# A change to a kernel

A Trainium2 kernel in Tile for eight cores. Each change is traced through the code before it is run; then its result is given, and at the end why.

## The inputs

From the reference program:

~~~python
D_MODEL = 1024
BATCH = 1
SEQ = 256
DEPTH = 2
CHUNK = 64
N_A_LAYERS = DEPTH // 2
N_B_LAYERS = DEPTH - N_A_LAYERS
A_HEADS = 8
A_HEAD_DIM = D_MODEL // A_HEADS
B_HEADS = 16
B_HEAD_DIM = D_MODEL // B_HEADS
LEFT_CHUNKS = 8
BAND = (LEFT_CHUNKS + 1) * CHUNK
REL_MIN = -(CHUNK - 1)
REL_MAX = 256
N_REL = REL_MAX - REL_MIN + 1
ATTN_SCALE = B_HEAD_DIM ** -0.5
N_GROUPS = 4
EXPERTS_PER_GROUP = 8
N_EXPERTS = N_GROUPS * EXPERTS_PER_GROUP
TOP_K = 2
D_EXPERT = 512
MOE_BLOCK = 256
D_PLE = 256
EPS = 1e-6
NEG_INF = -1e30
kernel_name = "yoco_hgrn2_chunkattn_hiermoe"
_drawn_inputs = setup_float32
def setup_float32(seed: int = 0) -> dict:
    key = jax.random.key(0)
    ks = jax.random.split(key, 24)
    f32 = jnp.float32
    D, F, E, G = D_MODEL, D_EXPERT, N_EXPERTS, N_GROUPS
    def nrm(k, shape, scale):
        return jax.random.normal(k, shape, f32) * scale
    def gain(k, shape):
        return 1.0 + 0.05 * jax.random.normal(k, shape, f32)
    return {
        "x": nrm(ks[0], (BATCH, SEQ, D), 1.0),
        "p": nrm(ks[1], (DEPTH, BATCH, SEQ, D_PLE), 1.0),
        "a_w_in": nrm(ks[2], (N_A_LAYERS, D, 4 * D), D ** -0.5),
        "a_lb_logits": nrm(ks[3], (N_A_LAYERS + 1, D), 0.1),
        "a_out_norm": gain(ks[4], (N_A_LAYERS, D)),
        "a_w_o": nrm(ks[5], (N_A_LAYERS, D, D), D ** -0.5),
        "kv_norm": gain(ks[6], (D,)),
        "w_kv": nrm(ks[7], (D, 2 * D), D ** -0.5),
        "b_w_q": nrm(ks[8], (N_B_LAYERS, D, D), D ** -0.5),
        "b_rel_bias": nrm(ks[9], (N_B_LAYERS, B_HEADS, N_REL), 0.5),
        "b_w_o": nrm(ks[10], (N_B_LAYERS, D, D), D ** -0.5),
        "norm_mix": gain(ks[11], (DEPTH, D)),
        "norm_ffn": gain(ks[12], (DEPTH, D)),
        "norm_ple": gain(ks[13], (DEPTH, D)),
        "moe_w_group": nrm(ks[14], (DEPTH, D, G), D ** -0.5),
        "moe_b_group": nrm(ks[15], (DEPTH, G), 0.01),
        "moe_w_expert": nrm(ks[16], (DEPTH, D, E), D ** -0.5),
        "moe_b_expert": nrm(ks[17], (DEPTH, E), 0.01),
        "moe_w_gate": nrm(ks[18], (DEPTH, E, D, F), D ** -0.5),
        "moe_w_up": nrm(ks[19], (DEPTH, E, D, F), D ** -0.5),
        "moe_w_down": nrm(ks[20], (DEPTH, E, F, D), F ** -0.5),
        "ple_w_proj": nrm(ks[21], (DEPTH, D_PLE, D), D_PLE ** -0.5),
        "ple_w_gate": nrm(ks[22], (DEPTH, D, D), D ** -0.5),
        "final_norm": gain(ks[23], (D,)),
    }
def setup_float32(seed=0):
    import zlib
    import numpy as np
    out = dict(_drawn_inputs(seed))
    spreads = {}
    factors = {'kv_norm': 3.638, 'norm_ple': 3.227, 'moe_b_group': 8.0, 'moe_b_expert': 5.076}
    for name, (base, spread) in spreads.items():
        noise = np.random.default_rng([zlib.crc32(name.encode()), seed]).standard_normal(out[name].shape)
        drawn = base * np.exp(spread * noise) if base else spread * noise
        out[name] = __import__('jax').numpy.asarray(drawn.astype(out[name].dtype))
    for name, factor in factors.items():
        out[name] = (out[name] * factor).astype(out[name].dtype)
    return out
def setup_inputs():
    return {k: jnp.asarray(v).astype(jnp.bfloat16) for k, v in setup_float32(0).items()}
~~~

## The kernel

This version passes the check below. Parts that the changes do not touch are left out, as marked.

~~~python
from contextlib import ExitStack
import concourse.bass as bass
from concourse import mybir
AX8 = ("core_a", "core_b", "hbm")
BF = mybir.dt.bfloat16
HF = mybir.dt.float16
FR = mybir.dt.float32r
F32 = mybir.dt.float32
ALU = mybir.AluOpType
AF = mybir.ActivationFunctionType
X = mybir.AxisListType.X
GROUPS = [list(range(8))]
EPS = 1e-6
D = 1024
WBUFS = 15
SHARE = {
    "snd": "xs", "snd1": "xs", "rcv": "xn0", "rcv1": "xn0", "oQall": "hT0", "wp1": "junk",
    "wq1": "winf", "wk1": "winq", "wv1": "winv", "wg0": "wino", "wob": "woa",
    "p0": "sig", "p0T": "lnf", "pp0": "k0", "pp1": "gc", "x2Q": "eg", "jQa": "l2", "jQb": "l2",
    "eQ": "et", "x3Q": "so", "ep0": "rso", "x2T": "xT", "x3T": "xTa", "xTb": "xT", "qkv": "S",
    "x2b": "kt", "oQ": "at", "x2QT": "sq0", "xmy": "oT0", "tp0": "v0", "oT1": "ki", "kT": "qd",
    "esm": "eb", "wn": "hid", "oall": "xb",
}
FLIGHT = 3300.0
def input_shard_spec():
    return {
        "a_lb_logits": (None, AX8),
        "a_out_norm": (None, AX8),
        "a_w_o": (None, None, AX8),
        "b_w_q": (None, None, AX8),
        "b_w_o": (None, None, AX8),
        "b_rel_bias": (None, AX8, None),
        "moe_w_gate": (None, AX8, None, None),
        "moe_w_up": (None, AX8, None, None),
        "moe_w_down": (None, AX8, None, None),
    }
class K:
    def __init__(self, tc, ins, outs, es):
        self.tc, self.nc, self.ins, self.out = tc, tc.nc, ins, outs[0]
        self.cp = es.enter_context(tc.sbuf_pool(name="cp", bufs=1))
        self.wk = es.enter_context(tc.sbuf_pool(name="wk", bufs=1))
        self.wp = es.enter_context(tc.sbuf_pool(name="wp", bufs=WBUFS))
        self.ps = es.enter_context(tc.psum_pool(name="ps", bufs=4))
        self.ps2 = es.enter_context(tc.psum_pool(name="ps2", bufs=2))
        self.bulk = []
        self.cost = []
        self.n = 0
        self.n_x = 0
        self.tab = None
    def uid(self, s):
        self.n += 1
        return f"{s}_{self.n}"
    def c(self, shape, dt, name):
        return self.cp.tile(shape, dt, name=name, tag=SHARE.get(name, name))
    def p1(self, shape, dt=F32):
        return self.ps.tile(shape, dt, name=self.uid("p1"), tag="p1")
    def p2(self, shape, dt=F32):
        return self.ps2.tile(shape, dt, name=self.uid("p2"), tag="p2")
    def w(self, shape, dt, tag):
        return self.wk.tile(shape, dt, name=self.uid(tag), tag=SHARE.get(tag, tag))
    def load(self, out, in_):
        tc = self.tc
        d = self.nc.sync.dma_start(out=out, in_=in_)
        if self.bulk:
            tc.add_manual_dep(d.ins, self.bulk[-1].ins.name, mybir.DependencyInfo(mybir.DependencyClass.NoSync, mybir.DependencyReason.DATA), reason="order")
        n = 1
        for q in out.shape:
            n *= q
        run = out.shape[-1] * 2
        cost = max(n * 2 / 330.0 * (2 if run < 512 else 1), 60.0)
        fly = cost
        for k in range(len(self.bulk) - 1, -1, -1):
            fly += self.cost[k]
            if (fly > FLIGHT and len(self.bulk) - k >= 4) or len(self.bulk) - k >= 8:
                tc.add_manual_dep(d.ins, self.bulk[k].ins.name, mybir.DependencyInfo(mybir.DependencyClass.Sync, mybir.DependencyReason.DATA), reason="flight")
                break
        self.cost.append(cost)
        self.bulk.append(d)
        return d
    def mm(self, out, lhsT, rhs, start, stop, **kw):
        return self.nc.tensor.matmul(out, lhsT, rhs, start=start, stop=stop, **kw)
    def tr(self, out, in_):
        n = in_.shape[0]
        idn = self.ident if in_.dtype == BF else self.identh
        return self.nc.tensor.transpose(out, in_, idn[0:n, 0:n])
    def act(self, out, in_, func, **kw):
        a = self.nc.scalar.activation(out, in_, func, **kw)
        if self.tab is not None:
            self.order(self.tab, a)
        return a
    def order(self, a, b):
        self.tc.add_manual_dep(b.ins, a.ins.name, mybir.DependencyInfo(mybir.DependencyClass.NoSync, mybir.DependencyReason.DATA), reason="order")
    def table(self, name, after=None):
        t = self.nc.scalar.preload_act_table_set(name)
        if after is not None:
            self.order(after, t)
        self.tab = t
    def sigm(self, out, in_, scale):
        u = self.w([128, in_.shape[-1]], F32, "sgu%d" % in_.shape[-1])
        self.act(u[:], in_, AF.Exp, scale=scale)
        self.act(u[:], u[:], AF.Ln, bias=1.0)
        self.act(out, u[:], AF.Exp, scale=-1.0)
    def rsqrt(self, out, in_, n):
        t = self.w(list(in_.shape), F32, "rsq%d" % in_.shape[-1])
        self.act(t[:], in_, AF.Ln, scale=1.0 / n, bias=self.epst[0 : in_.shape[0], :])
        self.act(out, t[:], AF.Exp, scale=-0.5)
    def gather_all(self, dst, src, pat):
        with self.tc.collective(replica_groups=GROUPS, shared_outs=[dst], sems=1) as cc:
            (r,) = cc.sems
            inc = cc.remote_dma_broadcast_einops(dst, src, remote_sem=r, repeat=pat)
            cc.wait_inc(r, inc, acquire=[dst])
    def all_to_all(self, dst, src, pat):
        with self.tc.collective(replica_groups=GROUPS, shared_outs=[dst], sems=1) as cc:
            (r,) = cc.sems
            inc = cc.remote_dma_broadcast_einops(dst, src, remote_sem=r, rearrange=pat)
            cc.wait_inc(r, inc, acquire=[dst])
    def setup(self):
        nc, ins = self.nc, self.ins
# ... lines 119 to 121 left out
        pid = self.pid_sp
# ... lines 123 to 127 left out
        def row8(ap, r0, n):
            nc.scalar.dma_start(out=rows[r0 : r0 + n, :], in_=ap)
# ... lines 130 to 137 left out
        for j, nm in ((1, "f"), (0, "q"), (2, "v"), (3, "o")):
# ... lines 139 to 145 left out
        self.wr, self.rb = [], []
# ... lines 147 to 161 left out
        g.affine_select(out=ident[:], in_=ones[:], pattern=[[-1, 128]], compare_op=ALU.is_equal, fill=0.0, base=0, channel_multiplier=1)
        identh = self.identh = c([128, 128], HF, "identh")
        nc.vector.tensor_copy(identh[:], ident[:])
        jrev = self.jrev = c([128, 128], BF, "jrev")
        g.affine_select(out=jrev[:], in_=ones[:], pattern=[[1, 128]], compare_op=ALU.is_equal, fill=0.0, base=-127, channel_multiplier=1)
        ust = self.ust = c([128, 128], BF, "ust")
        g.affine_select(out=ust[:], in_=ones[:], pattern=[[1, 128]], compare_op=ALU.is_gt, fill=0.0, base=0, channel_multiplier=-1)
# ... lines 169 to 174 left out
        io = self.iota = c([128, 32], F32, "iota")
        g.iota(io[:], pattern=[[1, 32]], base=-1000, channel_multiplier=0, allow_small_or_imprecise_dtypes=True)
        ktz = self.ktz = c([128, 4, 128], HF, "ktz")
        nc.gpsimd.memset(ktz[:], 0.0)
        qz = self.qz = c([128, 2, 256], HF, "qz")
        nc.gpsimd.memset(qz[:], 0.0)
        E = self.E = c([128, 2, 32], HF, "E")
        nc.vector.memset(E[:], 0.0)
        e16 = c([128, 16], F32, "e16")
        nc.vector.tensor_reduce(e16[:], ident[:].rearrange("p (R a) -> p a R", a=16), axis=X, op=ALU.add)
        nc.vector.tensor_copy(E[:, 0, 0:16], e16[:])
        nc.vector.tensor_copy(E[:, 1, 16:32], e16[:])
# ... lines 187 to 192 left out
        vec = self.vec = c([128, 64], F32, "vec")
        nc.vector.tensor_copy(vec[:], pr[:])
        self.gmix = [vec[:, 0:8], vec[:, 8:16]]
        self.gffn = [vec[:, 16:24], vec[:, 24:32]]
        self.gple = [vec[:, 32:40], vec[:, 40:48]]
        self.gkv = vec[:, 48:56]
        self.onorm = vec[:, 56:57]
        lb = self.lb = c([128, 4], F32, "lb")
        t = c([128, 2], F32, "lbt")
        nc.vector.tensor_sub(t[:, 0:1], vec[:, 58:59], vec[:, 57:58])
        self.act(t[:, 1:2], t[:, 0:1], AF.Exp)
        self.act(t[:, 1:2], t[:, 1:2], AF.Ln, bias=1.0)
        self.act(lb[:, 0:1], t[:, 1:2], AF.Exp, scale=-1.0)
        nc.vector.tensor_sub(lb[:, 1:2], t[:, 0:1], t[:, 1:2])
    def fold(self, w, g, n):
        self.nc.gpsimd.tensor_tensor(w.bitcast(HF), w, g.unsqueeze(2).to_broadcast([128, 8, n]), op=ALU.mult)
    def moe_loads(self, l):
        ins = self.ins
        gt, dn = [], []
        for k in range(8):
            t = self.wp.tile([128, 4, 2, 512], BF, name=f"wg{l}_{k}", tag="w")
            for j, nm in enumerate(("moe_w_gate", "moe_w_up")):
                for h in range(2):
                    self.load(t[:, 2 * h : 2 * h + 2, j, :], ins[nm][l, 2 * h : 2 * h + 2, 128 * k : 128 * (k + 1), :].rearrange("e p f -> p e f"))
            gt.append(t)
        for f in range(4):
            t = self.wp.tile([128, 4, D], BF, name=f"wd{l}_{f}", tag="w")
            for e in range(4):
                self.load(t[:, e, :], ins["moe_w_down"][l, e, 128 * f : 128 * (f + 1), :])
            dn.append(t)
        return gt, dn
    def mid_loads(self):
        nc, ins, pid = self.nc, self.ins, self.pid_sp
        pk = lambda ap: ap.rearrange("(r p) c -> p r c", p=128)
        self.p0 = self.c([128, 2, 256], BF, "p0")
        self.load(self.p0[:], ins["p"][0, 0].rearrange("(i p) k -> p i k", p=128))
        self.wp0 = self.c([128, 2, 128], BF, "wp0")
        self.load(self.wp0[:], pk(ins["ple_w_proj"][0, :, bass.ds(pid * 128, 128)]))
        self.wg0 = self.c([128, 8, 128], BF, "wg0")
        self.load(self.wg0[:], pk(ins["ple_w_gate"][0, :, bass.ds(pid * 128, 128)]))
        self.wqkv = [self.c([128, 8, 128], BF, nm) for nm in ("wq1", "wk1", "wv1")]
        self.load(self.wqkv[0][:], pk(ins["b_w_q"][0]))
        self.load(self.wqkv[1][:], pk(ins["w_kv"][:, bass.ds(pid * 128, 128)]))
        self.load(self.wqkv[2][:], pk(ins["w_kv"][:, bass.ds(pid * 128 + D, 128)]))
        self.wob = self.c([128, 8, 128], BF, "wob")
        self.load(self.wob[:], pk(ins["b_w_o"][0]))
        self.H = []
        rb = ins["b_rel_bias"][0]
        for h in range(2):
            h0 = self.c([128, 128], BF, f"h0{h}")
            h1 = self.c([128, 128], BF, f"h1{h}")
            nc.vector.memset(h0[0:64, 0:64], -1e30)
            def win(start, np_, nt):
                a = rb[h, start : start + 1]
                return bass.AP(a.tensor, a.offset, [[1, np_], [1, nt]])
            self.load(h0[64:128, :], win(0, 64, 128))
            self.load(h0[0:64, 64:128], win(0, 64, 64))
            self.load(h1[:], win(64, 128, 128))
            nc.vector.tensor_scalar(h0[:], h0[:], 8.0, None, op0=ALU.mult)
            nc.vector.tensor_scalar(h1[:], h1[:], 8.0, None, op0=ALU.mult)
            self.H.append((h0, h1))
        self.pm = self.c([32, 256], BF, "pm")
        self.load(self.pm[:], ins["p"][1, 0, bass.ds(pid * 32, 32), :])
        self.fold(self.wg0[:], self.gple[0], 128)
        self.fold(self.wqkv[0][:], self.gmix[1], 128)
        self.fold(self.wqkv[1][:], self.gkv, 128)
        self.fold(self.wqkv[2][:], self.gkv, 128)
    def mid_pre(self):
        nc = self.nc
        pt = self.p1([128, 2, 256], BF)
        for i in range(2):
            for k in range(2):
                self.tr(pt[:, k, 128 * i : 128 * (i + 1)], self.p0[:, i, 128 * k : 128 * (k + 1)])
        p0T = self.c([128, 2, 256], HF, "p0T")
        nc.vector.tensor_copy(p0T[:], pt[:])
        pp = self.p1([128, 2, 128])
        for i in range(2):
            for k in range(2):
                self.mm(pp[:, i, :], p0T[:, k, 128 * i : 128 * (i + 1)], self.wp0[:, k, :], k == 0, k == 1)
        self.pp0 = self.c([128, 2, 128], F32, "pp0")
        nc.vector.tensor_copy(self.pp0[:], pp[:])
        pmt = self.p1([128, 2, 32], BF)
        for k in range(2):
            self.tr(pmt[:, k, :], self.pm[:, 128 * k : 128 * (k + 1)])
        self.pmT = self.c([128, 2, 32], HF, "pmT")
        nc.vector.tensor_copy(self.pmT[:], pmt[:])
    def tail_loads(self):
        ins, nc = self.ins, self.nc
        self.wg1 = []
        for hf in range(2):
            t = self.wp.tile([128, 4, D], BF, name=f"wg1_{hf}", tag="w")
            for q in range(4):
                r = 4 * hf + q
                self.load(t[:, q, :], ins["ple_w_gate"][1, 128 * r : 128 * (r + 1), :])
            self.wg1.append(t)
        self.wp1 = self.c([128, 2, D], BF, "wp1")
        self.load(self.wp1[:], ins["ple_w_proj"][1].rearrange("(k p) c -> p k c", p=128))
        self.fnQ = self.c([128, 256], BF, "fnQ")
        for j in range(4):
            nc.sync.dma_start(out=self.fnQ[32 * j : 32 * (j + 1), :], in_=ins["final_norm"][256 * j : 256 * (j + 1)].partition_broadcast(32))
    def tail_pre(self):
        pp = self.p1([128, 256])
        for k in range(2):
            for j in range(4):
                self.mm(pp[32 * j : 32 * (j + 1), :], self.pmT[:, k, :], self.wp1[:, k, 256 * j : 256 * (j + 1)], k == 0, k == 1)
        self.pp1 = self.c([128, 256], F32, "pp1")
        self.nc.vector.tensor_copy(self.pp1[:], pp[:])
    def hgrn(self):
# ... lines 301 to 306 left out
        rs = c([128, 2], F32, "rs0")
        self.rsqrt(rs[:], ss[:], D)
        xn = c([128, 2, D], HF, "xn0")
        hT = c([128, 8, 256], HF, "hT0")
# ... lines 311 to 319 left out
        wf, wq, wv, wo = self.win
        def projT(w):
            p = self.p1([128, 256])
            for r in range(8):
                self.mm(p[:], w[:, r, :], hT[:, r, :], r == 0, r == 7)
            return p
        pf = projT(wf)
        pq = projT(wq)
        pv = self.p1([128, 2, 128])
# ... lines 329 to 331 left out
        po = projT(wo)
# ... lines 333 to 337 left out
        l2 = c([128, 256], F32, "l2")
        self.act(l2[:], u[:], AF.Ln, bias=1.0)
        lnf = c([128, 256], F32, "lnf")
# ... lines 341 to 349 left out
        ki = c([128, 256], FR, "ki")
        self.act(ki[:], z[:], AF.Exp, scale=-1.0, bias=self.lb[:, 1:2])
        self.act(v[:], pv[:], AF.Copy)
        qd = c([128, 256], FR, "qd")
        nc.vector.tensor_tensor(qd[:], pq[:], eg[:].rearrange("p c t -> p (c t)"), op=ALU.mult)
        kt = c([128, 256], HF, "kt")
        nc.vector.tensor_tensor(kt[:].rearrange("p (c t) -> p c t", c=4), ki[:].bitcast(F32).rearrange("p (c t) -> p c t", c=4), eg[:, :, 63:64].to_broadcast([128, 4, 64]), op=ALU.mult)
        pk = self.p1([128, 2, 128], HF)
# ... lines 358 to 363 left out
        at = c([128, 2, 128], HF, "at")
# ... lines 365 to 371 left out
        S = c([128, 3, 128], F32, "S")
# ... lines 373 to 384 left out
        so = c([128, 256], F32, "so")
# ... lines 386 to 391 left out
        rso = c([128, 256], F32, "rso")
        self.rsqrt(rso[:], pss[:], 128)
        t1 = c([128, 256], F32, "t1")
        nc.vector.scalar_tensor_tensor(t1[:], pO[:], self.onorm, so[:], op0=ALU.mult, op1=ALU.mult)
        oT = c([128, 256], HF, "oT0")
# ... lines 397 to 400 left out
        self.xT = c([128, 256], F32, "xT")
        nc.vector.tensor_copy(self.xT[:], px[:])
        return oT
    def share_x(self, xT, name):
        nc, c = self.nc, self.c
        pay = c([128, 258], HF, "pay" + name)
        nc.scalar.activation(pay[:, 0:256], xT[:], AF.Copy)
        sq = self.w([128, 256], HF, "sqs")
        nc.vector.tensor_tensor(sq[:], xT[:], xT[:], op=ALU.mult)
        pp = self.p1([128, 2])
        for i in range(2):
            self.mm(pp[:, i : i + 1], sq[:, 128 * i : 128 * (i + 1)], self.ones[:, 0:1], True, True)
        nc.vector.tensor_copy(pay[:, 256:258].bitcast(BF), pp[:])
        xall = self.wk.tile([128, 8, 258], HF, name="xall" + name, tag="xall" + "ab"[self.n_x % 2])
        self.n_x += 1
        self.gather_all(xall[:], pay[:], "R p f -> S p R f")
        ss = c([128, 2], F32, "ssx" + name)
        nc.vector.tensor_reduce(ss[:], xall[:, :, 256:258].bitcast(BF).rearrange("p r i -> p i r"), axis=X, op=ALU.add)
        rs = c([128, 2], F32, "rsx" + name)
        self.rsqrt(rs[:], ss[:], D)
        return xall, rs
    def out_proj(self, oT, wo, xT, name):
        nc, c = self.nc, self.c
        oall = self.wk.tile([128, 8, 256], HF, name="oall" + name, tag="xb")
        self.gather_all(oall[:], oT[:], "R p f -> S p R f")
        p = self.p1([128, 256])
        for r in range(8):
            self.mm(p[:], wo[:, r, :], oall[:, r, :], r == 0, r == 7)
        xn = c([128, 256], F32, "xT" + name)
        nc.vector.tensor_tensor(xn[:], p[:], xT[:], op=ALU.add)
        return xn
    def moe(self, l, xall, rs, gt, dn):
        nc, c, w = self.nc, self.c, self.w
        v = nc.vector
        pl = self.p1([128, 2, 36])
# ... lines 436 to 438 left out
        xb = self.wk.tile([128, 2, D], HF, name=f"xb{l}", tag="xb")
# ... lines 440 to 444 left out
        L = w([128, 2, 36], F32, "L")
# ... lines 446 to 459 left out
        M = w([128, 2, 32], F32, "M")
# ... lines 461 to 463 left out
        pp = self.p1([128, 2, 4])
# ... lines 465 to 469 left out
        last = self.act(ld[:], ld[:], AF.Exp)
# ... lines 471 to 475 left out
        XeT = c([128, 8, 128], HF, "XeT")
        for hf in range(2):
# ... lines 478 to 495 left out
        for i in range(2):
            self.tr(pst[:, 128 * i : 128 * (i + 1)], selg[:, i, :])
        selT = c([128, 256], HF, "selT")
        self.act(selT[:], pst[:], AF.Copy)
        pG = self.p2([128, 2, 512])
        for k in range(8):
            for j in range(2):
                for e in range(4):
                    self.mm(pG[32 * e : 32 * e + 32, j, :], XeT[:, k, 32 * e : 32 * e + 32], gt[k][:, e, j, :], k == 0, k == 7)
        eb = w([128, 512], F32, "eb")
        self.table("silu_and_others", last)
        last = self.act(eb[:], pG[:, 0, :], AF.Silu)
        self.table("natural_log_exp_and_others", last)
        hid = w([128, 512], HF, "hid")
        v.tensor_tensor(hid[:], pG[:, 1, :], eb[:], op=ALU.mult)
        ph = self.p1([128, 4, 128], HF)
        for f in range(4):
            self.tr(ph[:, f, :], hid[:, 128 * f : 128 * (f + 1)])
        hT = w([128, 4, 128], HF, "hT")
        v.tensor_copy(hT[:], ph[:])
        pY = self.p2([128, 2, 512])
        for f in range(4):
            for hf in range(2):
                for e in range(4):
                    self.mm(pY[32 * e : 32 * e + 32, hf, :], hT[:, f, 32 * e : 32 * e + 32], dn[f][:, e, 512 * hf : 512 * (hf + 1)], f == 0, f == 3)
        Y = w([128, 2, 512], HF, "Y")
        self.act(Y[:, 0, :], pY[:, 0, :], AF.Copy)
        v.tensor_copy(Y[:, 1, :], pY[:, 1, :])
        return Y, selT
    def combine0(self, Y, selT, xT):
        nc, c = self.nc, self.c
        snd = c([128, 8, 256], HF, "snd")
        Yf = Y[:].rearrange("p a b -> p (a b)")
        for q in range(4):
            p = self.p1([128, 2, 256])
            for u in range(2):
                r = 2 * q + u
                self.mm(p[:, u, :], Yf[:, 128 * r : 128 * (r + 1)], selT[:], True, True)
            if q % 2:
                self.act(snd[:, 2 * q : 2 * q + 2, :], p[:], AF.Copy)
            else:
                nc.vector.tensor_copy(snd[:, 2 * q : 2 * q + 2, :], p[:])
        rcv = c([128, 8, 256], HF, "rcv")
        self.all_to_all(rcv[:], snd[:], "R p S f -> S p R f")
        self.mid_pre()
        p = self.p1([128, 256])
        for r in range(8):
            self.mm(p[:], self.identh[:], rcv[:, r, :], r == 0, r == 7)
        x2 = c([128, 256], F32, "x2T")
        nc.vector.tensor_tensor(x2[:], p[:], xT[:], op=ALU.add)
        return x2
    def ple0(self, x2):
        nc, c = self.nc, self.c
        xall, rs = self.share_x(x2, "p0")
        pz = self.p1([128, 2, 128])
        for i in range(2):
            for r in range(8):
                self.mm(pz[:, i, :], xall[:, r, 128 * i : 128 * (i + 1)], self.wg0[:, r, :].bitcast(HF), r == 0, r == 7)
        nrs = c([128, 2], F32, "nrsp0")
        nc.vector.tensor_scalar(nrs[:], rs[:], -1.0, None, op0=ALU.mult)
        e = c([128, 2, 128], F32, "ep0")
        for i in range(2):
            self.sigm(e[:, i, :], pz[:, i, :], nrs[:, i : i + 1])
        t = c([128, 2, 128], HF, "tp0")
        nc.vector.tensor_tensor(t[:], e[:], self.pp0[:], op=ALU.mult)
        pt = self.p1([128, 256], HF)
        for i in range(2):
            self.tr(pt[:, 128 * i : 128 * (i + 1)], t[:, i, :])
        x3 = c([128, 256], F32, "x3T")
        nc.vector.tensor_tensor(x3[:], pt[:], x2[:], op=ALU.add)
        return x3
    def attn(self, xall, rs):
        nc, c = self.nc, self.c
        qkv = c([128, 2, 384], HF, "qkv")
        for i in range(2):
            p = self.p1([128, 384])
            for j in range(3):
                for r in range(8):
                    self.mm(p[:, 128 * j : 128 * (j + 1)], xall[:, r, 128 * i : 128 * (i + 1)], self.wqkv[j][:, r, :].bitcast(HF), r == 0, r == 7)
            self.act(qkv[:, i, :], p[:], AF.Copy, scale=rs[:, i : i + 1])
        pt = self.p1([128, 2, 256], HF)
        for j in range(2):
            for i in range(2):
                self.tr(pt[:, j, 128 * i : 128 * (i + 1)], qkv[:, i, 128 * j : 128 * (j + 1)])
        kT = c([128, 256], HF, "kT")
        for h in range(2):
            sl = slice(64 * h, 64 * h + 64)
            nc.vector.tensor_copy(self.qz[sl, h, :], pt[sl, 0, :])
        self.act(kT[:], pt[:, 1, :], AF.Copy)
        wT = c([128, 2, 3, 128], HF, "wT")
        pw = self.p1([128, 2, 3, 128], HF)
        for i in range(2):
            nk = 128 * (i + 1)
            p = self.p1([128, 2, nk])
            for h in range(2):
                self.mm(p[:, h, :], self.qz[:, h, 128 * i : 128 * (i + 1)], kT[:, 0:nk], True, False)
                for sb in range(i + 1):
                    self.mm(p[:, h, 128 * sb : 128 * (sb + 1)], self.H[h][i - sb][:], self.jrev[:], False, sb == i)
            mx = self.w([128, 2], F32, "mx")
            nc.vector.tensor_reduce(mx[:], p[:], axis=X, op=ALU.max)
            nc.vector.tensor_scalar(mx[:], mx[:], -0.125, None, op0=ALU.mult)
            sm = self.w([128, 2], F32, "sm")
            e = self.w([128, 2, 256], F32, "esm")
            for h in range(2):
                self.act(e[:, h, 0:nk], p[:, h, :], AF.Exp, scale=0.125, bias=mx[:, h : h + 1], accum_out=sm[:, h : h + 1])
            nc.vector.reciprocal(sm[:], sm[:])
            wn = self.w([128, 2, 256], HF, "wn")
            for h in range(2):
                nc.vector.tensor_scalar(wn[:, h, 0:nk], e[:, h, 0:nk], sm[:, h : h + 1], None, op0=ALU.mult)
                for sb in range(i + 1):
                    self.tr(pw[:, h, i + sb, :], wn[:, h, 128 * sb : 128 * (sb + 1)])
            nc.vector.tensor_copy(wT[:, :, i : 2 * i + 1, :], pw[:, :, i : 2 * i + 1, :])
        po = self.p1([128, 256])
        for h in range(2):
            for i in range(2):
                for sb in range(i + 1):
                    self.mm(po[64 * h : 64 * h + 64, 128 * i : 128 * (i + 1)], qkv[:, sb, 256 + 64 * h : 256 + 64 * h + 64], wT[:, h, i + sb, :], sb == 0, sb == i)
        oT = c([128, 256], HF, "oT1")
        nc.vector.tensor_copy(oT[:], po[:])
        return oT
    def tail(self, Y, selT, xall):
        nc, c = self.nc, self.c
# ... lines 618 to 628 left out
        xmy = c([128, 8, 32], HF, "xmy")
# ... lines 630 to 640 left out
        x2 = c([128, 256], F32, "x2Q")
        v.tensor_copy(x2[:], px[:])
        def rstd(x, nm):
            s = c([128, 1], F32, "sQ" + nm)
            jk = c([128, 256], F32, "jQ" + nm)
            self.act(jk[:], x, AF.Square, accum_out=s[:])
            p = self.p1([128, 1])
            self.mm(p[:], self.j4[:].rearrange("p j t -> p (j t)"), s[:], True, True)
            r = c([128, 1], F32, "rQ" + nm)
            self.rsqrt(r[:], p[:], D)
            return r
        x2b = c([128, 256], HF, "x2b")
        v.tensor_copy(x2b[:], px[:])
        rs = rstd(x2[:], "a")
        pt = self.p1([128, 2, 128], HF)
        xT = c([128, 2, 4, 32], HF, "x2QT")
        gp = self.gple[1].rearrange("p (j h) -> p h j", h=2)
        for h in range(2):
            self.tr(pt[:, h, :], x2b[:, 128 * h : 128 * (h + 1)])
        v.tensor_tensor(xT[:].rearrange("p h j t -> p (h j) t"), pt[:].rearrange("p h (j t) -> p (h j) t", j=4), self.gpl1[:].unsqueeze(2).to_broadcast([128, 8, 32]), op=ALU.mult)
        pz = self.p1([128, 256])
        for r in range(8):
            for j in range(4):
                self.mm(pz[32 * j : 32 * j + 32, :], xT[:, r % 2, r // 2, :], self.wg1[r // 4][:, r % 4, 256 * j : 256 * j + 256], r == 0, r == 7)
        nrs = c([128, 1], F32, "nrQ")
        v.tensor_scalar(nrs[:], rs[:], -1.0, None, op0=ALU.mult)
        e = c([128, 256], F32, "eQ")
        self.sigm(e[:], pz[:], nrs[:])
        v.tensor_tensor(e[:], e[:], self.pp1[:], op=ALU.mult)
        x3 = c([128, 256], F32, "x3Q")
# ... lines 671 to 674 left out
        oall = c([128, 8, 256], BF, "oQall")
        self.gather_all(oall[:], o[:], "R p f -> S p R f")
        dst = self.out[0].rearrange("(r t) (j f) -> j t r f", r=8, j=4)
        for j in range(4):
            eng = (nc.sync, nc.scalar)[j % 2]
            eng.dma_start(out=dst[j], in_=oall[32 * j : 32 * j + 32, :, :])
    def run(self):
        nc, c = self.nc, self.c
        self.setup()
        gt0, dn0 = self.moe_loads(0)
        for l in range(2):
            nc.vector.tensor_tensor(self.wr[l][:].bitcast(HF), self.wr[l][:], self.gffn[l].unsqueeze(2).to_broadcast([128, 8, 36]), op=ALU.mult)
        self.gpl1 = c([128, 8], F32, "gpl1")
        nc.vector.tensor_copy(self.gpl1[:].rearrange("p (h j) -> p h j", h=2), self.gple[1].rearrange("p (j h) -> p h j", h=2))
        oT = self.hgrn()
        xT = self.out_proj(oT, self.woa, self.xT, "a")
        xall, rs = self.share_x(xT, "m0")
        Y, selT = self.moe(0, xall, rs, gt0, dn0)
        self.mid_loads()
        gt1, dn1 = self.moe_loads(1)
        x2 = self.combine0(Y, selT, xT)
        x3 = self.ple0(x2)
        xall, rs = self.share_x(x3, "a1")
        oT = self.attn(xall, rs)
        xT = self.out_proj(oT, self.wob, x3, "b")
        xall, rs = self.share_x(xT, "m1")
        self.tail_loads()
        Y, selT = self.moe(1, xall, rs, gt1, dn1)
        self.tail(Y, selT, xall)
def kernel(tc, ins, outs):
    with ExitStack() as es:
        K(tc, ins, outs, es).run()
~~~

## The check

Each version is built for the chip and then run in the instruction-level simulator with its race detector on. The run must end, and the outputs must be finite and agree with the reference within bounds. A version can fail by a data race, a semaphore race, a deadlock, NaN or inf, wrong values, a read of memory that it has not written, or a refusal by the build. The simulator fills memory that was never written with NaN and refuses most reads of bytes that still belong to an earlier tile. Tile gives a tile its slot at its first write; tiles of one tag take their slots in the order in which the code first writes them, while other ready work may be reordered; a deadlock over slots is found when the kernel is built.

## Change 1, to the kernel above

~~~diff
--- before.py
+++ after.py
@@ -12,14 +12,14 @@
 GROUPS = [list(range(8))]
 EPS = 1e-6
 D = 1024
-WBUFS = 15
+WBUFS = 30
 SHARE = {
     "snd": "xs", "snd1": "xs", "rcv": "xn0", "rcv1": "xn0", "oQall": "hT0", "wp1": "junk",
     "wq1": "winf", "wk1": "winq", "wv1": "winv", "wg0": "wino", "wob": "woa",
     "p0": "sig", "p0T": "lnf", "pp0": "k0", "pp1": "gc", "x2Q": "eg", "jQa": "l2", "jQb": "l2",
-    "eQ": "et", "x3Q": "so", "ep0": "rso", "x2T": "xT", "x3T": "xTa", "xTb": "xT", "qkv": "S",
-    "x2b": "kt", "oQ": "at", "x2QT": "sq0", "xmy": "oT0", "tp0": "v0", "oT1": "ki", "kT": "qd",
-    "esm": "eb", "wn": "hid", "oall": "xb",
+    "eQ": "lnf", "ep0": "so", "x3Q": "rso", "x2T": "xT", "x3T": "xTa", "xTb": "xT", "bias": "S", "sc": "eb", "wn": "hid",
+    "x2b": "ki", "x2QT": "sq0", "xmy": "oT0", "tp0": "v0", "oT1": "ki", "kT": "qd", "qT": "t1", "vv": "at", "oQ": "kt",
+    "oall": "xb",
 }
 FLIGHT = 3300.0
 def input_shard_spec():
@@ -162,6 +162,8 @@
         g.affine_select(out=ident[:], in_=ones[:], pattern=[[-1, 128]], compare_op=ALU.is_equal, fill=0.0, base=0, channel_multiplier=1)
         identh = self.identh = c([128, 128], HF, "identh")
         nc.vector.tensor_copy(identh[:], ident[:])
+        onesh = self.onesh = c([128, 128], HF, "onesh")
+        nc.vector.memset(onesh[:], 1.0)
         jrev = self.jrev = c([128, 128], BF, "jrev")
         g.affine_select(out=jrev[:], in_=ones[:], pattern=[[1, 128]], compare_op=ALU.is_equal, fill=0.0, base=-127, channel_multiplier=1)
         ust = self.ust = c([128, 128], BF, "ust")
@@ -176,8 +178,10 @@
         g.iota(io[:], pattern=[[1, 32]], base=-1000, channel_multiplier=0, allow_small_or_imprecise_dtypes=True)
         ktz = self.ktz = c([128, 4, 128], HF, "ktz")
         nc.gpsimd.memset(ktz[:], 0.0)
-        qz = self.qz = c([128, 2, 256], HF, "qz")
-        nc.gpsimd.memset(qz[:], 0.0)
+        self.H = []
+        for h in range(2):
+            self.H.append((c([128, 128], BF, f"h0{h}"), c([128, 128], BF, f"h1{h}")))
+            nc.vector.memset(self.H[h][0][0:64, 0:64], -1e30)
         E = self.E = c([128, 2, 32], HF, "E")
         nc.vector.memset(E[:], 0.0)
         e16 = c([128, 16], F32, "e16")
@@ -196,6 +200,8 @@
         self.gffn = [vec[:, 16:24], vec[:, 24:32]]
         self.gple = [vec[:, 32:40], vec[:, 40:48]]
         self.gkv = vec[:, 48:56]
+        self.gq = c([128, 8], F32, "gq")
+        nc.vector.tensor_scalar(self.gq[:], vec[:, 8:16], 0.125, None, op0=ALU.mult)
         self.onorm = vec[:, 56:57]
         lb = self.lb = c([128, 4], F32, "lb")
         t = c([128, 2], F32, "lbt")
@@ -208,85 +214,89 @@
         self.nc.gpsimd.tensor_tensor(w.bitcast(HF), w, g.unsqueeze(2).to_broadcast([128, 8, n]), op=ALU.mult)
     def moe_loads(self, l):
         ins = self.ins
-        gt, dn = [], []
-        for k in range(8):
-            t = self.wp.tile([128, 4, 2, 512], BF, name=f"wg{l}_{k}", tag="w")
-            for j, nm in enumerate(("moe_w_gate", "moe_w_up")):
+        g, u, d = [], [], []
+        for dst, nm in ((g, "moe_w_gate"), (u, "moe_w_up")):
+            for k in range(8):
+                t = self.wp.tile([128, 4, 512], BF, name=f"{nm}{l}_{k}", tag="w")
                 for h in range(2):
-                    self.load(t[:, 2 * h : 2 * h + 2, j, :], ins[nm][l, 2 * h : 2 * h + 2, 128 * k : 128 * (k + 1), :].rearrange("e p f -> p e f"))
-            gt.append(t)
-        for f in range(4):
-            t = self.wp.tile([128, 4, D], BF, name=f"wd{l}_{f}", tag="w")
-            for e in range(4):
-                self.load(t[:, e, :], ins["moe_w_down"][l, e, 128 * f : 128 * (f + 1), :])
-            dn.append(t)
-        return gt, dn
+                    self.load(t[:, 2 * h : 2 * h + 2, :], ins[nm][l, 2 * h : 2 * h + 2, 128 * k : 128 * (k + 1), :].rearrange("e p f -> p e f"))
+                dst.append(t)
+        for hf in range(2):
+            for f in range(4):
+                t = self.wp.tile([128, 4, 512], BF, name=f"wd{l}_{hf}_{f}", tag="w")
+                for h in range(2):
+                    self.load(t[:, 2 * h : 2 * h + 2, :], ins["moe_w_down"][l, 2 * h : 2 * h + 2, 128 * f : 128 * (f + 1), 512 * hf : 512 * (hf + 1)].rearrange("e p f -> p e f"))
+                d.append(t)
+        return g, u, d
     def mid_loads(self):
         nc, ins, pid = self.nc, self.ins, self.pid_sp
         pk = lambda ap: ap.rearrange("(r p) c -> p r c", p=128)
+        self.wg0 = self.c([128, 8, 128], BF, "wg0")
+        self.load(self.wg0[:], pk(ins["ple_w_gate"][0, :, bass.ds(pid * 128, 128)]))
         self.p0 = self.c([128, 2, 256], BF, "p0")
         self.load(self.p0[:], ins["p"][0, 0].rearrange("(i p) k -> p i k", p=128))
         self.wp0 = self.c([128, 2, 128], BF, "wp0")
         self.load(self.wp0[:], pk(ins["ple_w_proj"][0, :, bass.ds(pid * 128, 128)]))
-        self.wg0 = self.c([128, 8, 128], BF, "wg0")
-        self.load(self.wg0[:], pk(ins["ple_w_gate"][0, :, bass.ds(pid * 128, 128)]))
         self.wqkv = [self.c([128, 8, 128], BF, nm) for nm in ("wq1", "wk1", "wv1")]
         self.load(self.wqkv[0][:], pk(ins["b_w_q"][0]))
         self.load(self.wqkv[1][:], pk(ins["w_kv"][:, bass.ds(pid * 128, 128)]))
         self.load(self.wqkv[2][:], pk(ins["w_kv"][:, bass.ds(pid * 128 + D, 128)]))
-        self.wob = self.c([128, 8, 128], BF, "wob")
-        self.load(self.wob[:], pk(ins["b_w_o"][0]))
-        self.H = []
         rb = ins["b_rel_bias"][0]
         for h in range(2):
-            h0 = self.c([128, 128], BF, f"h0{h}")
-            h1 = self.c([128, 128], BF, f"h1{h}")
-            nc.vector.memset(h0[0:64, 0:64], -1e30)
             def win(start, np_, nt):
                 a = rb[h, start : start + 1]
                 return bass.AP(a.tensor, a.offset, [[1, np_], [1, nt]])
+            h0, h1 = self.H[h]
             self.load(h0[64:128, :], win(0, 64, 128))
             self.load(h0[0:64, 64:128], win(0, 64, 64))
             self.load(h1[:], win(64, 128, 128))
-            nc.vector.tensor_scalar(h0[:], h0[:], 8.0, None, op0=ALU.mult)
-            nc.vector.tensor_scalar(h1[:], h1[:], 8.0, None, op0=ALU.mult)
-            self.H.append((h0, h1))
+        self.wob = self.c([128, 8, 128], BF, "wob")
+        self.load(self.wob[:], pk(ins["b_w_o"][0]))
         self.pm = self.c([32, 256], BF, "pm")
         self.load(self.pm[:], ins["p"][1, 0, bass.ds(pid * 32, 32), :])
+    def mid_pre0(self):
+        nc = self.nc
         self.fold(self.wg0[:], self.gple[0], 128)
-        self.fold(self.wqkv[0][:], self.gmix[1], 128)
+        pt = self.p1([128, 2, 256], BF)
+        for i in range(2):
+            for k in range(2):
+                self.tr(pt[:, k, 128 * i : 128 * (i + 1)], self.p0[:, i, 128 * k : 128 * (k + 1)])
+        p0T = self.c([128, 2, 256], BF, "p0T")
+        nc.vector.tensor_copy(p0T[:], pt[:])
+        pp = self.p1([128, 256])
+        for k in range(2):
+            self.mm(pp[:], self.wp0[:, k, :], p0T[:, k, :], k == 0, k == 1)
+        self.pp0 = self.c([128, 256], F32, "pp0")
+        self.act(self.pp0[:], pp[:], AF.Copy)
+        self.fold(self.wqkv[0][:], self.gq, 128)
+    def mid_pre1(self):
+        nc = self.nc
         self.fold(self.wqkv[1][:], self.gkv, 128)
         self.fold(self.wqkv[2][:], self.gkv, 128)
-    def mid_pre(self):
-        nc = self.nc
-        pt = self.p1([128, 2, 256], BF)
-        for i in range(2):
-            for k in range(2):
-                self.tr(pt[:, k, 128 * i : 128 * (i + 1)], self.p0[:, i, 128 * k : 128 * (k + 1)])
-        p0T = self.c([128, 2, 256], HF, "p0T")
-        nc.vector.tensor_copy(p0T[:], pt[:])
-        pp = self.p1([128, 2, 128])
-        for i in range(2):
-            for k in range(2):
-                self.mm(pp[:, i, :], p0T[:, k, 128 * i : 128 * (i + 1)], self.wp0[:, k, :], k == 0, k == 1)
-        self.pp0 = self.c([128, 2, 128], F32, "pp0")
-        nc.vector.tensor_copy(self.pp0[:], pp[:])
+        self.bias = self.c([128, 2, 3, 128], BF, "bias")
+        for h in range(2):
+            pb = self.p1([128, 3, 128])
+            for blk, j in ((0, 0), (1, 1), (2, 0)):
+                self.mm(pb[:, blk, :], self.H[h][j][:], self.jrev[:], True, True)
+            if h:
+                self.act(self.bias[:, h], pb[:], AF.Copy)
+            else:
+                nc.vector.tensor_copy(self.bias[:, h], pb[:])
         pmt = self.p1([128, 2, 32], BF)
         for k in range(2):
             self.tr(pmt[:, k, :], self.pm[:, 128 * k : 128 * (k + 1)])
-        self.pmT = self.c([128, 2, 32], HF, "pmT")
+        self.pmT = self.c([128, 2, 32], BF, "pmT")
         nc.vector.tensor_copy(self.pmT[:], pmt[:])
     def tail_loads(self):
         ins, nc = self.ins, self.nc
         self.wg1 = []
-        for hf in range(2):
-            t = self.wp.tile([128, 4, D], BF, name=f"wg1_{hf}", tag="w")
-            for q in range(4):
-                r = 4 * hf + q
-                self.load(t[:, q, :], ins["ple_w_gate"][1, 128 * r : 128 * (r + 1), :])
+        for qr in range(4):
+            t = self.wp.tile([128, 2, D], BF, name=f"wg1_{qr}", tag="w")
+            self.load(t[:], ins["ple_w_gate"][1, 256 * qr : 256 * (qr + 1), :].rearrange("(q p) c -> p q c", p=128))
             self.wg1.append(t)
         self.wp1 = self.c([128, 2, D], BF, "wp1")
-        self.load(self.wp1[:], ins["ple_w_proj"][1].rearrange("(k p) c -> p k c", p=128))
+        for k in range(2):
+            self.load(self.wp1[:, k, :], ins["ple_w_proj"][1, 128 * k : 128 * (k + 1), :])
         self.fnQ = self.c([128, 256], BF, "fnQ")
         for j in range(4):
             nc.sync.dma_start(out=self.fnQ[32 * j : 32 * (j + 1), :], in_=ins["final_norm"][256 * j : 256 * (j + 1)].partition_broadcast(32))
@@ -419,6 +429,16 @@
         rs = c([128, 2], F32, "rsx" + name)
         self.rsqrt(rs[:], ss[:], D)
         return xall, rs
+    def spread(self, rs, name):
+        v = self.nc.vector
+        dg = self.w([128, 2, 128], HF, "dg")
+        for i in range(2):
+            v.tensor_scalar(dg[:, i, :], self.identh[:], rs[:, i : i + 1], None, op0=ALU.mult)
+        p = self.p1([128, 256])
+        self.mm(p[:], self.onesh[:], dg[:].rearrange("p i t -> p (i t)"), True, True)
+        rb = self.w([128, 256], F32, "rsb")
+        self.act(rb[:], p[:], AF.Copy)
+        return rb
     def out_proj(self, oT, wo, xT, name):
         nc, c = self.nc, self.c
         oall = self.wk.tile([128, 8, 256], HF, name="oall" + name, tag="xb")
@@ -429,7 +449,7 @@
         xn = c([128, 256], F32, "xT" + name)
         nc.vector.tensor_tensor(xn[:], p[:], xT[:], op=ALU.add)
         return xn
-    def moe(self, l, xall, rs, gt, dn):
+    def moe(self, l, xall, rs, wts):
         nc, c, w = self.nc, self.c, self.w
         v = nc.vector
         pl = self.p1([128, 2, 36])
@@ -497,30 +517,35 @@
             self.tr(pst[:, 128 * i : 128 * (i + 1)], selg[:, i, :])
         selT = c([128, 256], HF, "selT")
         self.act(selT[:], pst[:], AF.Copy)
-        pG = self.p2([128, 2, 512])
-        for k in range(8):
-            for j in range(2):
+        gw, uw, dw = wts
+        pG = self.p1([128, 512])
+        pU = self.p1([128, 512])
+        for pX, wx in ((pG, gw), (pU, uw)):
+            for k in range(8):
                 for e in range(4):
-                    self.mm(pG[32 * e : 32 * e + 32, j, :], XeT[:, k, 32 * e : 32 * e + 32], gt[k][:, e, j, :], k == 0, k == 7)
+                    self.mm(pX[32 * e : 32 * e + 32, :], XeT[:, k, 32 * e : 32 * e + 32], wx[k][:, e, :], k == 0, k == 7)
         eb = w([128, 512], F32, "eb")
         self.table("silu_and_others", last)
-        last = self.act(eb[:], pG[:, 0, :], AF.Silu)
+        last = self.act(eb[:], pG[:], AF.Silu)
         self.table("natural_log_exp_and_others", last)
         hid = w([128, 512], HF, "hid")
-        v.tensor_tensor(hid[:], pG[:, 1, :], eb[:], op=ALU.mult)
+        v.tensor_tensor(hid[:], pU[:], eb[:], op=ALU.mult)
         ph = self.p1([128, 4, 128], HF)
         for f in range(4):
             self.tr(ph[:, f, :], hid[:, 128 * f : 128 * (f + 1)])
         hT = w([128, 4, 128], HF, "hT")
         v.tensor_copy(hT[:], ph[:])
-        pY = self.p2([128, 2, 512])
-        for f in range(4):
-            for hf in range(2):
+        Y = w([128, 2, 512], HF, "Y")
+        for hf in range(2):
+            pY = self.p1([128, 512])
+            for f in range(4):
                 for e in range(4):
-                    self.mm(pY[32 * e : 32 * e + 32, hf, :], hT[:, f, 32 * e : 32 * e + 32], dn[f][:, e, 512 * hf : 512 * (hf + 1)], f == 0, f == 3)
-        Y = w([128, 2, 512], HF, "Y")
-        self.act(Y[:, 0, :], pY[:, 0, :], AF.Copy)
-        v.tensor_copy(Y[:, 1, :], pY[:, 1, :])
+                    self.mm(pY[32 * e : 32 * e + 32, :], hT[:, f, 32 * e : 32 * e + 32], dw[4 * hf + f][:, e, :], f == 0, f == 3)
+            if hf:
+                self.act(Y[:, 1, 0:256], pY[:, 0:256], AF.Copy)
+                v.tensor_copy(Y[:, 1, 256:512], pY[:, 256:512])
+            else:
+                self.act(Y[:, 0, :], pY[:], AF.Copy)
         return Y, selT
     def combine0(self, Y, selT, xT):
         nc, c = self.nc, self.c
@@ -537,7 +562,7 @@
                 nc.vector.tensor_copy(snd[:, 2 * q : 2 * q + 2, :], p[:])
         rcv = c([128, 8, 256], HF, "rcv")
         self.all_to_all(rcv[:], snd[:], "R p S f -> S p R f")
-        self.mid_pre()
+        self.mid_pre0()
         p = self.p1([128, 256])
         for r in range(8):
             self.mm(p[:], self.identh[:], rcv[:, r, :], r == 0, r == 7)
@@ -547,71 +572,72 @@
     def ple0(self, x2):
         nc, c = self.nc, self.c
         xall, rs = self.share_x(x2, "p0")
-        pz = self.p1([128, 2, 128])
-        for i in range(2):
-            for r in range(8):
-                self.mm(pz[:, i, :], xall[:, r, 128 * i : 128 * (i + 1)], self.wg0[:, r, :].bitcast(HF), r == 0, r == 7)
-        nrs = c([128, 2], F32, "nrsp0")
-        nc.vector.tensor_scalar(nrs[:], rs[:], -1.0, None, op0=ALU.mult)
-        e = c([128, 2, 128], F32, "ep0")
-        for i in range(2):
-            self.sigm(e[:, i, :], pz[:, i, :], nrs[:, i : i + 1])
-        t = c([128, 2, 128], HF, "tp0")
-        nc.vector.tensor_tensor(t[:], e[:], self.pp0[:], op=ALU.mult)
-        pt = self.p1([128, 256], HF)
-        for i in range(2):
-            self.tr(pt[:, 128 * i : 128 * (i + 1)], t[:, i, :])
+        self.mid_pre1()
+        pz = self.p1([128, 256])
+        for r in range(8):
+            self.mm(pz[:], self.wg0[:, r, :].bitcast(HF), xall[:, r, 0:256], r == 0, r == 7)
+        rb = self.spread(rs, "p0")
+        e = c([128, 256], F32, "ep0")
+        nc.vector.tensor_tensor(e[:], pz[:], rb[:], op=ALU.mult)
+        self.sigm(e[:], e[:], -1.0)
+        nc.vector.tensor_tensor(e[:], e[:], self.pp0[:], op=ALU.mult)
         x3 = c([128, 256], F32, "x3T")
-        nc.vector.tensor_tensor(x3[:], pt[:], x2[:], op=ALU.add)
+        nc.vector.tensor_tensor(x3[:], e[:], x2[:], op=ALU.add)
         return x3
     def attn(self, xall, rs):
         nc, c = self.nc, self.c
-        qkv = c([128, 2, 384], HF, "qkv")
-        for i in range(2):
-            p = self.p1([128, 384])
-            for j in range(3):
-                for r in range(8):
-                    self.mm(p[:, 128 * j : 128 * (j + 1)], xall[:, r, 128 * i : 128 * (i + 1)], self.wqkv[j][:, r, :].bitcast(HF), r == 0, r == 7)
-            self.act(qkv[:, i, :], p[:], AF.Copy, scale=rs[:, i : i + 1])
-        pt = self.p1([128, 2, 256], HF)
-        for j in range(2):
-            for i in range(2):
-                self.tr(pt[:, j, 128 * i : 128 * (i + 1)], qkv[:, i, 128 * j : 128 * (j + 1)])
-        kT = c([128, 256], HF, "kT")
-        for h in range(2):
-            sl = slice(64 * h, 64 * h + 64)
-            nc.vector.tensor_copy(self.qz[sl, h, :], pt[sl, 0, :])
-        self.act(kT[:], pt[:, 1, :], AF.Copy)
+        v = nc.vector
+        wq, wk, wv = self.wqkv
+        rb = None
+        qk = []
+        for w, nm in ((wk, "kT"), (wq, "qT")):
+            p = self.p1([128, 256])
+            for r in range(8):
+                self.mm(p[:], w[:, r, :].bitcast(HF), xall[:, r, 0:256], r == 0, r == 7)
+            if rb is None:
+                rb = self.spread(rs, "a1")
+            t = c([128, 256], HF, nm)
+            v.tensor_tensor(t[:], p[:], rb[:], op=ALU.mult)
+            qk.append(t)
+        kT, qT = qk
+        ps = self.p2([128, 2, 512])
+        for i in range(2):
+            for h in range(2):
+                sl = slice(64 * h, 64 * h + 64)
+                self.mm(ps[:, h, 128 * i : 128 * i + 128 * (i + 1)], qT[sl, 128 * i : 128 * (i + 1)], kT[sl, 0 : 128 * (i + 1)], True, True)
+        pv = self.p1([128, 2, 128])
+        vv = c([128, 2, 128], HF, "vv")
+        for i in range(2):
+            for r in range(8):
+                self.mm(pv[:, i, :], xall[:, r, 128 * i : 128 * (i + 1)], wv[:, r, :].bitcast(HF), r == 0, r == 7)
+        for i in range(2):
+            self.act(vv[:, i, :], pv[:, i, :], AF.Copy, scale=rs[:, i : i + 1])
+        bias = self.bias[:].rearrange("p h b t -> p h (b t)")
+        sc = self.w([128, 2, 384], F32, "sc")
+        mx = self.w([128, 2, 2], F32, "mx")
+        sm = self.w([128, 2, 2], F32, "sm")
+        wn = self.w([128, 2, 384], HF, "wn")
         wT = c([128, 2, 3, 128], HF, "wT")
-        pw = self.p1([128, 2, 3, 128], HF)
-        for i in range(2):
-            nk = 128 * (i + 1)
-            p = self.p1([128, 2, nk])
+        po = self.p1([128, 256])
+        oT = c([128, 256], HF, "oT1")
+        for i in range(2):
+            cs = slice(128 * i, 128 * i + 128 * (i + 1))
+            v.tensor_tensor(sc[:, :, cs], ps[:, :, cs], bias[:, :, cs], op=ALU.add)
+            v.tensor_reduce(mx[:, i, :], sc[:, :, cs], axis=X, op=ALU.max)
+            v.tensor_scalar(mx[:, i, :], mx[:, i, :], -1.0, None, op0=ALU.mult)
             for h in range(2):
-                self.mm(p[:, h, :], self.qz[:, h, 128 * i : 128 * (i + 1)], kT[:, 0:nk], True, False)
+                self.act(sc[:, h, cs], sc[:, h, cs], AF.Exp, bias=mx[:, i, h : h + 1], accum_out=sm[:, i, h : h + 1])
+            v.reciprocal(sm[:, i, :], sm[:, i, :])
+            pw = self.p1([128, 2, i + 1, 128], HF)
+            for h in range(2):
+                v.tensor_scalar(wn[:, h, cs], sc[:, h, cs], sm[:, i, h : h + 1], None, op0=ALU.mult)
                 for sb in range(i + 1):
-                    self.mm(p[:, h, 128 * sb : 128 * (sb + 1)], self.H[h][i - sb][:], self.jrev[:], False, sb == i)
-            mx = self.w([128, 2], F32, "mx")
-            nc.vector.tensor_reduce(mx[:], p[:], axis=X, op=ALU.max)
-            nc.vector.tensor_scalar(mx[:], mx[:], -0.125, None, op0=ALU.mult)
-            sm = self.w([128, 2], F32, "sm")
-            e = self.w([128, 2, 256], F32, "esm")
+                    self.tr(pw[:, h, sb, :], wn[:, h, 128 * (i + sb) : 128 * (i + sb + 1)])
+            v.tensor_copy(wT[:, :, i : 2 * i + 1, :], pw[:])
             for h in range(2):
-                self.act(e[:, h, 0:nk], p[:, h, :], AF.Exp, scale=0.125, bias=mx[:, h : h + 1], accum_out=sm[:, h : h + 1])
-            nc.vector.reciprocal(sm[:], sm[:])
-            wn = self.w([128, 2, 256], HF, "wn")
-            for h in range(2):
-                nc.vector.tensor_scalar(wn[:, h, 0:nk], e[:, h, 0:nk], sm[:, h : h + 1], None, op0=ALU.mult)
                 for sb in range(i + 1):
-                    self.tr(pw[:, h, i + sb, :], wn[:, h, 128 * sb : 128 * (sb + 1)])
-            nc.vector.tensor_copy(wT[:, :, i : 2 * i + 1, :], pw[:, :, i : 2 * i + 1, :])
-        po = self.p1([128, 256])
-        for h in range(2):
-            for i in range(2):
-                for sb in range(i + 1):
-                    self.mm(po[64 * h : 64 * h + 64, 128 * i : 128 * (i + 1)], qkv[:, sb, 256 + 64 * h : 256 + 64 * h + 64], wT[:, h, i + sb, :], sb == 0, sb == i)
-        oT = c([128, 256], HF, "oT1")
-        nc.vector.tensor_copy(oT[:], po[:])
+                    self.mm(po[64 * h : 64 * h + 64, 128 * i : 128 * (i + 1)], vv[:, sb, 64 * h : 64 * h + 64], wT[:, h, i + sb, :], sb == 0, sb == i)
+            self.act(oT[:, 128 * i : 128 * (i + 1)], po[:, 128 * i : 128 * (i + 1)], AF.Copy)
         return oT
     def tail(self, Y, selT, xall):
         nc, c = self.nc, self.c
@@ -661,7 +687,7 @@
         pz = self.p1([128, 256])
         for r in range(8):
             for j in range(4):
-                self.mm(pz[32 * j : 32 * j + 32, :], xT[:, r % 2, r // 2, :], self.wg1[r // 4][:, r % 4, 256 * j : 256 * j + 256], r == 0, r == 7)
+                self.mm(pz[32 * j : 32 * j + 32, :], xT[:, r % 2, r // 2, :], self.wg1[r // 2][:, r % 2, 256 * j : 256 * j + 256], r == 0, r == 7)
         nrs = c([128, 1], F32, "nrQ")
         v.tensor_scalar(nrs[:], rs[:], -1.0, None, op0=ALU.mult)
         e = c([128, 256], F32, "eQ")
@@ -681,7 +707,7 @@
     def run(self):
         nc, c = self.nc, self.c
         self.setup()
-        gt0, dn0 = self.moe_loads(0)
+        w0 = self.moe_loads(0)
         for l in range(2):
             nc.vector.tensor_tensor(self.wr[l][:].bitcast(HF), self.wr[l][:], self.gffn[l].unsqueeze(2).to_broadcast([128, 8, 36]), op=ALU.mult)
         self.gpl1 = c([128, 8], F32, "gpl1")
@@ -689,9 +715,9 @@
         oT = self.hgrn()
         xT = self.out_proj(oT, self.woa, self.xT, "a")
         xall, rs = self.share_x(xT, "m0")
-        Y, selT = self.moe(0, xall, rs, gt0, dn0)
+        Y, selT = self.moe(0, xall, rs, w0)
         self.mid_loads()
-        gt1, dn1 = self.moe_loads(1)
+        w1 = self.moe_loads(1)
         x2 = self.combine0(Y, selT, xT)
         x3 = self.ple0(x2)
         xall, rs = self.share_x(x3, "a1")
@@ -699,7 +725,7 @@
         xT = self.out_proj(oT, self.wob, x3, "b")
         xall, rs = self.share_x(xT, "m1")
         self.tail_loads()
-        Y, selT = self.moe(1, xall, rs, gt1, dn1)
+        Y, selT = self.moe(1, xall, rs, w1)
         self.tail(Y, selT, xall)
 def kernel(tc, ins, outs):
     with ExitStack() as es:
~~~

### Trace

1. The hunks in order.
   - `WBUFS` goes 15 to 30. `SHARE` moves tags: eQ→lnf, ep0→so, x3Q→rso, bias→S, sc→eb, x2b→ki, qT→t1, vv→at, oQ→kt.
   - setup: `onesh` is new, `qz` is removed, the `H` tiles with their memset move here, and `gq` is new.
   - `moe_loads`: 24 tiles [128,4,512] per layer, tag "w".
   - `mid_loads`: reordered, with the ×8 scalings and the folds removed.
   - `mid_pre` is split into `mid_pre0` and `mid_pre1`; `bias` is new; `p0T` and `pmT` become BF.
   - `tail_loads`: four tiles [128,2,D] for wg1, and wp1 in halves.
   - `spread` is new: tags "dg" and "rsb", one p1 bank.
   - moe: pG, pU and two pY become p1 banks.
   - ple0 and attn are rewritten: feature-major layout, `ps` in p2.
   - tail: wg1 indexing. run: `w0`, `w1`.

2. Weight pool. Before: 15 × 4·2·512·2 = 15 × 8192 = 122880 bytes. After: 30 × 4·512·2 = 30 × 4096 = 122880 bytes. A wg1 tile is 2·1024·2 = 4096, so no slot grows. Does the ring deadlock? Layer 0 takes tiles 0–23, layer 1 takes 24–47, wg1 takes 48–51. Layer 1 from tile 30 needs 18 slots freed by `moe(0)`, which comes earlier in the code. The wg1 tiles are written before `moe(1)` and need 52−30 = 22 releases. `moe(0)` gives 24, so no load waits for a matmul behind it.

3. Weight indices. Gate and up: tile k is read as `wx[k][:, e, :]`. The down tiles are appended hf outer, f inner, and read `dw[4 * hf + f]`: first (0,0)=0, middle (0,3)=3, last (1,3)=7, all correct. For wg1, tile qr covers rows 256qr + 128q + p; r=5 reads tile 2, q=1, rows 640–767 = 128·5. The wp1 halves fill k=0 and k=1.

4. Moved `H`. Who writes its bytes? The memset covers [0:64,0:64], and the loads cover [64:128,:], [0:64,64:128] and all of h1. Its tags are unshared. Since the ×8 is gone, is the scale consistent? Formerly exp took 0.125·(qk + 8b). Now `gq` carries 0.125 into wq and the bias stays plain, giving qk/8 + b. `gq` reads `vec[:, 8:16]`, which is gmix[1], after vec is written. Consistent.

5. `fold` calls `g.unsqueeze(2)`, and `self.gq` is a tile passed without `[:]`, where the older arguments were slices of vec. Can a tile answer `unsqueeze`? No printed line settles this either way. It stays a small doubt about the builder and carries no finding.

6. `bias`. `pb` is 3·128·4 = 1536 bytes, one bank. Each of its three matmuls has start and stop true on its own columns; by the Trainium skill's PSUM page a first matmul clears bits but not data, so none is damaged. Blocks are (0,H0), (1,H1), (2,H0). The old pair (i,sb) used H[i−sb] and sits at i+sb: (0,0)→0, (1,0)→1, (1,1)→2. They match. The −1e30 survives BF, and the jrev zeros multiply finite numbers. `bias` takes 1536 bytes in tag S, equal to S itself (3·128·4).

7. `mid_pre0` and ple0 layout. `pp` = wp0ᵀ·p0T gives [feature, token], two k steps in one group. `pz` = wg0ᵀ·xall[:, r, 0:256] gives the same layout, and x2 is also feature-major, so the old transposes are not needed. wg0 is folded in `mid_pre0` before use; wk and wv are folded in `mid_pre1`, called in ple0 before attn; wq in `mid_pre0`. All four are read through `bitcast(HF)` as the fold writes them. `pmT` is now BF beside BF wp1.

8. `spread`. dg[p,i,t] = δ(p,t)·rs[p,i]; onesh has all ones, so p[m,(i t)] = rs[t,i] on every partition. That is the per-token factor wanted along the free dimension. Both operands are HF and only rs is rounded, by about 2⁻¹¹. onesh is memset in setup. dg and rsb are written twice (p0, a1); the second write follows the last read of the first.

9. moe banks. Could pG, pU, ph and pY exhaust four p1 slots? pG ends at Silu and pU at `hid`, before ph is needed; then ph, pY0, pY1 each end at their copies. The unprinted psum tiles of moe cannot be checked. Within pX the four e outputs lie in different quadrants, and k==0 starts each one, so no group clears another. The last pY is read by ScalarE [0:256] and VectorE [256:512] in one bank. The skill's PSUM page says two reads there collide, but the dependency tracker serializes any same-bank pair of two engines in one tensor, which closes it.

10. attn scores. `ps` [128,2,512] F32 is two banks, one per h. The h=0 matmuls use rows 0–63, the h=1 ones rows 64–127. The PSUM page forbids different row tiles in one bank at the same time. Do they meet? h=0 always writes bank 0 and h=1 always bank 1, so the two row tiles are kept apart. Both operands of each matmul start at partition 64h. Columns: i=0 writes 0:128, i=1 writes 128:384, all inside 512, each with start and stop true. These are the ranges read by `cs`.

11. attn softmax. sc = ps + bias has one PSUM input and one SBUF input. The max over X gives [128,2], negated into `mx[:, i, :]`. Exp runs per head with accum_out into `sm[:, i, h]`, then the reciprocal. The diagonal block always leaves a finite maximum, so the sum is at least 1. wn blocks i+sb go to pw[:,h,sb], and the copy fills wT 0:1 then 1:3; PV reads wT[:,h,i+sb] with vv[:,sb]. Every read has a writer.

12. attn PSUM slots. Order of first writes: p_k, the spread bank, p_q, pv, pw0, po, pw1. p_k is held while the spread bank fills: two live. Later po lives with one pw. Never five. po: ScalarE reads columns 0:128 while i=1 matmuls want the same bank; the same-bank tracking orders them. h=0 and h=1 take different quadrants, the data of i=0 is already complete, and i=1's start clears bits only.

13. Shared tags, cp pool. lnf: lnf, p0T, eQ. so: so, ep0. ki: ki, oT1, x2b; oT1 is last read by the gather in out_proj "b", before tail. kt: kt, oQ. at: at, vv. t1: t1, qT. qd: qd, kT. None has an older tile read after a newer one's first write in printed lines; in left-out lines of hgrn and tail nothing can be said. In wk, `sc` grows eb from 2048 to 3072 and `wn` grows hid from 1024 to 1536.

14. Space. Added: onesh 256, gq 32, dg 512, rsb 1024, eb 1024, hid 512. Removed: qz 1024 and the small nrsp0, with et (1024, formerly the tag of eQ) and sgu128 (512) if nothing unseen uses them. Growth is then near 768 bytes and the total cannot be formed from the printed lines.

15. Loads. mid_loads waits only for tags of hgrn and out_proj "a"; both precede it, and moe_loads(1) queues behind. The NoSync chain and flight dependencies point only backward, so no cycle arises.

16. Weighing. No certain fault was found. The riskiest new access is the half-row matmul into `ps`, closed by `ps[:, h, ...]` giving each row half its own bank. What remains are the bare `self.gq`, the unprinted total of space and the unprinted moe tiles. The forecast is a pass.

Verdict before the run: it passes the check (chance of passing: 77 in 100).

### Result

The version passed the check.

## Why change 1 passed

A near version deadlocked:

~~~text
concourse.bass_interp.DeadlockException: Deadlock detected!
Tile jQa_1342 (needed by I-1343, InstActivation from kernel.py::87) is waiting for a slot of tag 'l2' of pool 'cp' (bufs=1); all of that tag's slots are held by x2b_1339.
If the tiles on a line above must be live at the same time, raise bufs= for their tag or give some of them another tag.
Core 0, ins I-1345, InstMatmult from kernel.py::81 deadlocked waiting for instruction I-1343, InstActivation from kernel.py::87 to complete in instruction I-1345
Core 0, ins I-1348, InstActivation from kernel.py::87 deadlocked waiting for instruction I-1345, InstMatmult from kernel.py::81 to complete in instruction I-1348
[cut]
~~~

From that version to this one:

~~~diff
--- before.py
+++ after.py
@@ -19,5 +19,5 @@
     "p0": "sig", "p0T": "lnf", "pp0": "k0", "pp1": "gc", "x2Q": "eg", "jQa": "l2", "jQb": "l2",
     "eQ": "lnf", "ep0": "so", "x3Q": "rso", "x2T": "xT", "x3T": "xTa", "xTb": "xT", "bias": "S", "sc": "eb", "wn": "hid",
-    "x2b": "l2", "x2QT": "sq0", "xmy": "oT0", "tp0": "v0", "oT1": "ki", "kT": "qd", "qT": "rso", "vv": "at", "oQ": "kt",
+    "x2b": "ki", "x2QT": "sq0", "xmy": "oT0", "tp0": "v0", "oT1": "ki", "kT": "qd", "qT": "t1", "vv": "at", "oQ": "kt",
     "oall": "xb",
 }
~~~

The place most easily broken is the `SHARE` tag of `x2b` in `tail`. `v.tensor_copy(x2b[:], px[:])` gives `x2b` its slot. Then `rstd(x2[:], "a")` writes `jQa`, and only after that do the transposes `self.tr(pt[:, h, :], x2b[:, 128 * h : 128 * (h + 1)])` read `x2b`. The two tiles are therefore live together in code order, and pool `cp` has `bufs=1`.

The near version had `"x2b": "l2"`, and `jQa` is also `l2`. Its message says `jQa_1342`, needed by I-1343, waits for a slot held by `x2b_1339`, and that the matmul I-1345 waits for I-1343. That matmul is likely the `self.j4` product in `rstd`. The transposes that would free `x2b` stand behind it in the code on the same engine. Their `pt` has tag `p1`, as that product's `p` has, and tiles of one tag are first written in code order, so the transposes cannot be moved ahead of it and the cycle closes. The part of the message that would name them is cut, so that last link rests on the printed code.

The differing line also moves `qT` from `rso` to `t1`, which the printed part of the message does not name. Here `"x2b": "ki"` keeps it right: the earlier printed holder of `ki`, `oT1`, is last read by the gather in `out_proj`, before `tail`. The kernel before the change had `"x2b": "kt"`, likewise apart from `l2`. The rule, from the message: tiles that must be live together cannot share a one-slot tag. The near version is a build-time deadlock, so nothing reaches a chip.

The trace in hindsight. The forecast was right. Step 13 decided it in part: it placed `x2b` in `ki` after `oT1`, whose last reader precedes `tail`. It never set `x2b` against `jQa` in `l2`, the pair the near version deadlocked on, and step 16 named the `ps` matmuls as riskiest instead. The pass settles step 5's doubt on the bare `self.gq` and the simulator build's space total of step 14. Steps 9, 13 and 14 left unprinted tiles of `moe`, `hgrn` and `tail` open.

To carry over. When a change moves tiles between tags of a one-slot pool, list every tile first written between the moved tile's write and its last read, and check that none of them carries the new tag, helper scratch such as `jk` included.
